# A change to a kernel

A Trainium2 kernel in raw Bass. Each change is traced through the code before it is run; then its result is given, and at the end why.

## The inputs

From the reference program:

~~~python
D_MODEL = 2048
BATCH = 1
SEQ = 256
DEPTH = 1
CTX_LEN = 256
GRID_W = 64
MIX_W = 2 * D_MODEL
SSD_W = MIX_W // 2
SSD_HEADS = 32
SSD_HEAD_DIM = SSD_W // SSD_HEADS
SSD_GROUPS = 8
SSD_STATE = 128
SSD_CHUNK = 128
CONV_W = 5
MLP_W = MIX_W - SSD_W
MLP_GROUPS = 16
MLP_GROUP_DIM = MLP_W // MLP_GROUPS
MLP_CHUNK = 128
GN = SSD_GROUPS * SSD_STATE
XBC_W = SSD_W + 2 * GN
DT_W = 2 * SSD_HEADS
IN_W = XBC_W + DT_W + SSD_W + 3 * MLP_W
EPS = 1e-6
DEPTH_2 = 2
N_EVEN = (DEPTH_2 + 1) // 2
N_ODD = DEPTH_2 // 2
A_HEAD_DIM = 64
A_HEADS = D_MODEL // 128
A_KV_HEADS = A_HEADS // 8
A_WIDTH = A_HEADS * A_HEAD_DIM
A_KV_WIDTH = A_KV_HEADS * A_HEAD_DIM
WINDOW = 128
A_BLOCK = 128
ROPE_THETA = 10000.0
B_HEAD_DIM = 128
B_HEADS = (D_MODEL // 2) // B_HEAD_DIM
B_WIDTH = B_HEADS * B_HEAD_DIM
B_CHUNK = 16
LB_FLOOR = 1e-30
C_HEAD_DIM = 128
C_HEADS = D_MODEL // C_HEAD_DIM
C_WIDTH = C_HEADS * C_HEAD_DIM
C_BLOCK = 128
EVEN_IN = sum(EVEN_SPLITS)
EVEN_MIX = A_WIDTH + B_WIDTH
def setup_inputs(seed=0):
    out = dict(first_inputs(seed))
    for name, value in second_inputs(seed + 1).items():
        if name != "x":
            out[name + "_2"] = value
    return out
def setup_inputs(seed=0):
    import zlib
    import numpy as np
    out = dict(_drawn_inputs(seed))
    spreads = {}
    factors = {'ctx': 4.622,
     'c_ctx': 4.426,
     'b_ada': 4.169,
     'g_post': 3.173,
     'conv_b': 8.0,
     'd_skip': 5.058,
     'g_ssd': 4.526,
     'g_v': 8.0,
     'b_s': 5.33,
     'g_mlp': 4.696,
     'ln_even_2': 4.652,
     'q_norm_a_2': 8.0,
     'k_norm_a_2': 8.0,
     'sinks_a_2': 7.825,
     'g_norm_b_2': 7.903,
     'ln_odd_2': 5.619}
    for name, (base, spread) in spreads.items():
        noise = np.random.default_rng([zlib.crc32(name.encode()), seed]).standard_normal(out[name].shape)
        drawn = base * np.exp(spread * noise) if base else spread * noise
        out[name] = __import__('jax').numpy.asarray(drawn.astype(out[name].dtype))
    for name, factor in factors.items():
        out[name] = (out[name] * factor).astype(out[name].dtype)
    return out
~~~

## The kernel

This version passes the check below. Parts that the changes do not touch are left out, as marked.

~~~python
import numpy as np
import concourse.bass as bass
from concourse import mybir
from contextlib import ExitStack
F32 = mybir.dt.float32
F32R = mybir.dt.float32r
ALU = mybir.AluOpType
ACT = mybir.ActivationFunctionType
AX = mybir.AxisListType
P = 128
D = 2048
KT = D // P
SEQ = 256
NT = SEQ // P
EPS = 1e-6
NCOL = 512
UPC = 8
# ... lines 18 to 25 left out
IN_W = XBC_W + DT_W + 4 * SSD_W
# ... lines 27 to 49 left out
CONST = [("ident", 128), ("le", 128), ("lt", 128), ("ge", 128), ("gt", 128), ("one", 128),
# ... lines 51 to 76 left out
PHASES = [
    ("B0", 1, "wide", 512), ("BD", 1, "pair", 320), ("B1", 1, "half", 256), ("X", 4, "wide", 512), ("C", 2, "feat", 512),
# ... lines 79 to 81 left out
    ("AK", 1, "tok", 256), ("AQ", 2, "tok", 512), ("BI", 2, "tok", 512), ("BG", 2, "tok", 512), ("AG", 2, "tok", 512),
    ("O2", 4, "tok", 512),
    ("CQ0", 1, "feat", 512), ("CK0", 1, "feat", 512), ("CV0", 1, "tok", 512),
    ("CR", 9, "quad", 512), ("CG", 4, "tok", 512), ("O3", 4, "tok", 512),
# ... lines 86 to 96 stand in the diff
    LOADS.insert(max(AW4, _at - (4 if _m < 14 else 0)), ("w", 0, _m))
EARLY, RING = 3, 7
def ada_slot(n):
    return n if n < EARLY else EARLY + (n - EARLY) % RING
# ... lines 101 to 141 left out
def two_blocks_kernel(nc, ins, out):
    chunk0, c = {}, 0
    before, told = {}, {}
    uses, tells = [0] * 4, [0] * 4
    for name, n, mode, _ in PHASES:
# ... lines 147 to 165 left out
    def at(name, kb, shape, dt=F32):
        t = nc.alloc_sbuf_tensor_at(name, shape, dt, offset=base + int(kb * 1024))
        return t
    RAW = at("raw", 0, [P, 4, 2, NCOL])
    RAW7 = at("raw_first", 128, [P, RING, 4, 2, 256])
    RAW3 = at("raw_early", 48, [P, EARLY, 4, 2, 256])
    ada_raw = lambda n: RAW3[:, n] if n < EARLY else RAW7[:, ada_slot(n) - EARLY]
    WHI = at("w_hi", 16, [P, 4, 2, NCOL], F32R)
    WLO = at("w_lo", 32, [P, 4, 2, NCOL], F32R)
    HHI = at("h_hi", 48, [P, 2, KT, SEQ], F32R)
    HLO = at("h_lo", 80, [P, 2, KT, SEQ], F32R)
    kb = 192
    CON = at("con", kb, [P, NCONST]); kb += NCONST * 4 / 1024
# ... lines 179 to 181 left out
    MOD = at("mod", kb, [P, 6, KT]); kb += 0.375
    ADAV = at("ada_v", kb, [P, 48, 2]); kb += 0.375
    STAT = at("stat", kb, [P, 64]); kb += 0.25
    DTV = at("dt", kb, [P, 4, 64]); kb += 1
    ACS = at("acs", kb, [P, 3, NT, 64]); kb += 1.5
    WCX = at("w_ctx", kb, [P, NT, 64]); kb += 0.5
    ART = at("acs_rows", kb, [64, SEQ]); kb += 1
    assert kb * 1024 + base <= nc.sbuf_usable_end, kb
    con = lambda n, r=P: CON[0:r, CAT[n]:CAT[n] + dict(CONST)[n]]
# ... lines 191 to 197 stand in the diff
    IDD = at("ident_pair", 126.5, [P, 64])
    SC = at("c_wide", 190, [P, KT, 32])
    HF = at("h_f", 186, [P, 2, 2 * SEQ])
    BT = at("bT", 112, [P, GROUPS, SEQ])
# ... lines 202 to 215 left out
    T = at("t", 96, [P, NT, D])
# ... lines 217 to 236 left out
    GNC = at("g_norm_b_col", kb2 + 0.5625, [P, 1])
# ... lines 238 to 276 left out
    OC = at("oc", 96, [P, NT, D])
    QF = at("cq", 160, [P, 2, 4, SEQ])
    KF = at("ck", 168, [P, 2, 4, SEQ])
# ... lines 280 to 283 left out
    ACC = [nc.alloc_psum_tensor(f"acc{b}", [P, 512], F32) for b in range(4)]
    SB = [nc.alloc_psum_tensor(f"side{b}", [P, 512], F32) for b in range(4)]
    ctx = ExitStack()
    with ctx:
        def sem(name):
# ... lines 289 to 295 stand in the diff
        hi_ready, lo_ready, unit_used = sem("hi_ready"), sem("lo_ready"), sem("unit_used")
        acc_done = [sem(f"acc_done{b}") for b in range(3)]
        acc_free = [sem(f"acc_free{b}") for b in range(4)]
        vec_ok, ada_done, ada_ok, mod_ok = sem("vec_ok"), sem("ada_done"), sem("ada_ok"), sem("mod_ok")
        pair_ok, zero_ok = sem("ident_pair_ok"), sem("zero_ok")
        h_ok = sem("h_ok")
        xt_in = gate_in + [x_in]
        act_seq, dve_seq = sem("act_seq"), sem("dve_seq")
        dtc_ok, dt_turned = sem("dtc_ok"), sem("dt_turned")
        z_ok, conv_ok, silu_ok, t_done, t_free = sem("z_ok"), sem("conv_ok"), sem("silu_ok"), sem("t_done"), sem("t_free")
        dtr_ok, dte_ok, dtl_ok, a_ok, cums_done, cums_ok = sem("dtr_ok"), sem("dte_ok"), sem("dtl_ok"), sem("a_ok"), sem("cums_done"), sem("cums_ok")
        xw_ok, st_done, st_free, bg_ok = sem("xw_ok"), sem("st_done"), sem("st_free"), sem("bg_ok")
        ws_in, gv_in = sem("ws_in"), sem("gv_in")
        v_ok, vstd_ok, vn_ok, sg_done, sg_ok = (sem(n) for n in ("v_ok", "vstd_ok", "vn_ok", "sg_done", "sg_ok"))
        gb_ok, yd_ok, cb_done, cbs_ok, yo_done, yo_used, masked, e_ok, m_ok, y_done, y_ok = (sem(n) for n in (
            "gb_ok", "yd_ok", "cb_done", "cbs_ok", "yo_done", "yo_used", "masked", "e_ok", "m_ok", "y_done", "y_ok"))
        t_ok, gate_ok, gate_free, tsq_ok, tstd_ok, tn_ok, h_turned, h_hi, h_lo = (sem(n) for n in (
            "t_ok", "gate_ok", "gate_free", "tsq_ok", "tstd_ok", "tn_ok", "h_turned", "h_hi", "h_lo"))
        yg_ok, ysq_ok, ystd_ok, yn_ok = (sem(n) for n in (
            "yg_ok", "ysq_ok", "ystd_ok", "yn_ok"))
        gg_done, gg_ok, osq_ok, o_ok, ostd_ok, x_ok = (sem(n) for n in (
            "gg_done", "gg_ok", "osq_ok", "o_ok", "ostd_ok", "x_ok"))
        nsq_ok, nrt_ok, rstd_ok = sem("norm_squares_ok"), sem("norm_root_ok"), sem("rstd_ok")
        rb_done, fs_ok = sem("rstd_rows_done"), sem("feat_scaled_ok")
        nb_in, hm_in, lb_sem, sig_ok, ki_ok, bq_ok = (sem(n) for n in (
            "nb_in", "hm_in", "lb_sem", "sig_ok", "ki_ok", "bq_ok"))
        wl_ok, at_done, at_ok, bi_ok = (sem(n) for n in (
            "wl_ok", "at_done", "at_ok", "bi_ok"))
        aq_ok, asq_ok, arms_ok, rope_ok, aq_turned, qt_ok = (sem(n) for n in (
            "aq_ok", "asq_ok", "arms_ok", "rope_ok", "aq_turned", "qt_ok"))
        sc_done, side_free, ms_ok, pe_ok, pt_done, pt_ok, pv_done, ya_ok = (sem(n) for n in (
            "sc_done", "side_free", "ms_ok", "p_exp_ok", "pt_done", "pt_ok", "pv_done", "ya_ok"))
        ob_done, obc_ok, obr_ok, y2_turned, y2_hi, yb_ok = (sem(n) for n in (
            "ob_done", "obc_ok", "obr_ok", "y2_turned", "y2_hi", "yb_ok"))
        y2_lo, aw_ok = sem("y2_lo"), sem("aw_ok")
        qk_ok, cv_ok, n3_ok, z_done, ab_ok, spm_ok, sum_done, w3_ok, oc_done, oc_ok = (sem(n) for n in (
            "qk_ok", "cv_ok", "n3_ok", "z_done", "ab_ok", "spm_ok", "sum_done", "w3_ok", "oc_done", "oc_ok"))
        zm_ok = sem("zm_ok")
        stored = sem("stored")
        rows_in = [sem(f"rows_in{x}") for x in range(2)]
        def full(eng, ph, j, b, i=0, step=1):
            if b == banks_of(ph, mode_of[ph], j)[-1]:
                last = 2 * UPC - 1 if ph == "B0" else (chunk0[ph] + j + 1) * UPC
# ... lines 339 to 344 stand in the diff
                self.eng, self.s, self.n, self.loop = eng, s, 0, None
            def __call__(self, ins):
                self.n += 1
                ins.then_inc(self.s, 1)
                at_ = self.n if self.loop is None else self.n + self.loop[0] * self.loop[1]
# ... lines 350 to 364 left out
        def split_steps(eng, one, ph, c, j, mid, evict, last=False, before_evict=3, start=3):
# ... lines 366 to 378 left out
        def _(sp):
            sp.dma_start(CON[:, 0:P], dram["const_a"][:, 0:P]).then_inc(con_in, 16)
            for i in range(4):
                sp.dma_start(XT[:, i // 2, i % 2 * 8:i % 2 * 8 + 8, :].rearrange("p k t -> p (k t)"), dram["x_cols"][i]).then_inc(xt_in[i], 16)
            for kind, e, u in LOADS:
                if kind == "ada":
# ... lines 385 to 387 left out
                    sp.dma_start(ada_raw(n).rearrange("p j h n -> p (j h n)"), dram["ada_units"][n]).then_inc(ada_in[ada_slot(n)], 16)
# ... lines 389 to 457 left out
            for q in range(4):
                for x in range(3):
                    load("CR", C3 + 3 * q + x, 0, "w_in_odd_2", x * D + q * NCOL, NCOL)
            run("CG", "w_in_odd_2", 3 * D)
# ... lines 462 to 468 left out
                sp.dma_start(out_t[:, t, 3 * NCOL:], X1[:, t, 3 * NCOL:]).then_inc(stored, 16)
            sp.wait_ge(stored, 96)
        @block.tensor
# ... lines 472 to 480 stand in the diff
                    bank = SB[1:3] if mode == "pair" else ACC
# ... lines 482 to 488 stand in the diff
                            for x, (l, r) in enumerate(passes(w, h)):
# ... lines 490 to 496 stand in the diff
                            nc.tensor.matmul(SB[0][:].rearrange("p (a t) -> p a t", a=2), w, HHI[:, :, kt, :],
                                             start=first and kk == 0, stop=last and kk == 1, skip_group_check=True)
                            o = nc.tensor.matmul(SB[0][0:64, :].rearrange("p (a t) -> p a t", a=2), w[:, 0:64], HLO[:, :, kt, :],
                                                 start=False, stop=last and kk == 1, skip_group_check=True)
                        done = [(0, o)]
                elif mode == "feat":
                    for b4 in range(4):
                        b = 2 * pair + b4 // 2
                        for kk in range(2):
                            kt = 2 * u + kk
                            w = (WHI[:, s, kk, b4 * P:(b4 + 1) * P], WLO[:, s, kk, b4 * P:(b4 + 1) * P])
                            h = (HHI[:, 0, kt, :], HLO[:, 0, kt, :])
# ... lines 509 to 514 left out
                else:
                    for t in ts:
                        b = 2 * pair + t
                        for kk in range(2):
                            kt = (2 * u + kk + turn) % KT
# ... lines 520 to 531 left out
            def chunk(ph, c, j, i=0, hooks={}, kt0=0, first=True, last=True, pair=None, mode=None, turn=0, ahead={}, split=False):
                mode = mode_of[ph] if mode is None else mode
                pair = pair_of(ph, j) if pair is None else pair
                for u in range(4 if split else UPC):
                    free = {}
# ... lines 537 to 547 left out
                    done = unit(ph, c, u, pair, first and u == 0, lastu, kt0, mode, turn, free=free)
                    done[-1][1].then_inc(unit_used, 1)
                    if u in hooks:
                        hooks[u]()
                if split:
                    for t in range(NT):
                        for u in range(4, UPC):
                            done = unit(ph, c, u, pair, False, u == UPC - 1, kt0, mode, turn, ts=(t,))
                            if t:
                                done[-1][1].then_inc(unit_used, 1)
                            if t == 0 and u in hooks:
                                hooks[u]()
# ... lines 560 to 604 stand in the diff
                pe.wait_ge(silu_ok, n + 1)
                if n >= 4:
                    pe.wait_ge(t_free, n - 3)
                elif cb == 0:
                    pe.wait_ge(dtc_ok, 1)
                elif cb < 3:
                    pe.wait_ge(z_ok, 4 + cb)
                for t in range(NT):
                    o = nc.tensor.transpose(SB[cb][:, t * P:(t + 1) * P], CV[:, cb, ZX + t * P:ZX + (t + 1) * P], con("ident"))
# ... lines 614 to 619 left out
                    o = nc.tensor.transpose(SB[cb][:, t * P:(t + 1) * P], v, con("ident"))
# ... lines 621 to 751 left out
            def turn_half(src, ok, n_ok, x, k0, prior):
# ... lines 753 to 758 left out
                for k in range(2):
                    for t in range(NT):
                        kt = 2 * x + k
                        o = nc.tensor.transpose(SB[b][:, k * SEQ + t * P:k * SEQ + (t + 1) * P], src[:, t, kt * P:(kt + 1) * P], con("ident"))
# ... lines 763 to 794 left out
                    o = nc.tensor.matmul(SB[3][:, t * P:(t + 1) * P], ST3[:, 12 + t:13 + t].to_broadcast([P, P]), con("ident"),
                                         start=True, stop=True)
# ... lines 797 to 827 left out
            def turn_q(n):
# ... lines 829 to 833 left out
                for y in range(2):
                    for t in range(NT):
                        pair = 2 * (n - (n > 2)) + y
                        src = KD[:, t, y].rearrange("p c e -> p (c e)") if n == 2 else AQ[:, t, pair * P:(pair + 1) * P]
                        o = nc.tensor.transpose(SB[n % 4][:, y * SEQ + t * P:y * SEQ + (t + 1) * P], src, con("ident"))
# ... lines 839 to 859 left out
                    o = nc.tensor.transpose(SB[2 + h % 2][:, k * P:(k + 1) * P], PA[:, h % 4, k * P:(k + 1) * P], con("ident"))
# ... lines 861 to 932 left out
            def stick_scores(h):
# ... lines 934 to 939 left out
                nc.tensor.matmul(b[:, 256:384], k[:, P:], q[:, P:], start=False, stop=True,
                                 skip_group_check=True).then_inc(z_done, 1)
            def stick_sums(h):
# ... lines 943 to 946 left out
                for s in parts:
                    o = nc.tensor.matmul(b[:, 128:256], NEG3[:, 1, :], s[:, 256:384], start=False, stop=True,
                                         skip_group_check=True)
# ... lines 950 to 990 left out
            chunk("O3", C3 + 16, 0, kt0=KT, hooks=beats3(16),
                  ahead={u: (lambda u=u: pe.wait_ge(y2_lo, 16 + u + 1)) for u in range(UPC)})
# ... lines 993 to 995 left out
        def _(act):
            seq = Seq(act, act_seq)
            def hi(c, u, n):
                act.wait_ge(raw_in[u % 4], (c * 2 + (u // 4 + 1)) * 16)
                if not (isinstance(c, int) and c * UPC + u < 4):
                    act.wait_ge(unit_used, c * UPC + (u - 3))
                act.copy(WHI[:, u % 4, :, 0:n], RAW[:, u % 4, :, 0:n]).then_inc(hi_ready, 1)
            act.dma_start(VT[:, 0, 0:32], dram["vecs"][:, 0:32]).then_inc(con_in, 16)
            act.wait_ge(con_in, 32)
            act.activation(VT[:, 0, 0:32], VT[:, 0, 0:32], ACT.Silu).then_inc(vec_ok, 1)
            act.wait_ge(vec_ok, 1)
            act.copy(SC[:, :, 0:2], VT[:, 0, 0:32].rearrange("p (s k) -> p k s", s=2)).then_inc(sc_ok, 1)
# ... lines 1008 to 1027 stand in the diff
                o.then_inc(hh_ok, 1)
            def z_out(z, bank):
                act.copy(grid(z)[:, :, 2:2 + GRID_W], rows(bank))
                act.copy(z[:, ZX + 2:ZX + 2 + SEQ], bank[:, SEQ:]).then_inc(z_ok, 1)
            def evict_pair():
                act.wait_ge(unit_used, 2 * UPC)
                for b in range(2):
                    z_out(ZB2[:, b, :], SB[1 + b])
                act.copy(DTC[:], SB[0][:]).then_inc(dtc_ok, 1)
            def evict_wide(n, c, i=0, ph="B0", j=0):
                for b in banks_of(ph, mode_of[ph], j):
                    full(act, ph, j, b, i)
                    if ph not in ("B0", "B1"):
# ... lines 1041 to 1046 left out
            def evict_feat(n, ph, j):
                for b4 in range(4):
# ... lines 1049 to 1053 left out
                    act.copy(grid(ZB[:, b4])[:, :, 2:2 + GRID_W], rows(ACC[b][:, (b4 % 2) * SEQ:(b4 % 2 + 1) * SEQ])).then_inc(z_ok, 1)
# ... lines 1055 to 1072 left out
            def dt_exp():
                act.wait_ge(dtr_ok, 2)
                act.activation(AW[:, 1], AW[:, 1], ACT.Exp, scale=-1.0).then_inc(dte_ok, 1)
                act.activation(AW[:, 2, 0], BCS[:, 64:128], ACT.Exp)
                act.wait_ge(dte_ok, 1)
                act.activation(AW[:, 1], AW[:, 1], ACT.Ln, bias=1.0).then_inc(dtl_ok, 1)
            def cum_out():
                act.wait_ge(cums_done, 1)
                s = SB[2][:, 0:128].rearrange("p (t h) -> p t h", t=NT)
                act.copy(ACS[:, 0], s).then_inc(cums_ok, 1)
                act.activation(ACS[:, 1], s, ACT.Copy, scale=-1.0).then_inc(cums_ok, 1)
# ... lines 1084 to 1090 left out
            def states_out(k):
                act.wait_ge(st_done, k * 2 + 1)
                for d in range(2):
                    act.wait_ge(st_done, k * 2 + d + 1)
                    act.copy(ST[:, d, bass.ds(k * 512, 512)], SB[d][:]).then_inc(st_free, 1)
            H = lambda f, *a: (lambda: f(*a))
            def first_hi(m):
                act.wait_ge(raw_in[m % 4], (m // 4 + 1) * 16)
                if m >= 4:
                    act.wait_ge(unit_used, m - 3)
                n = 320 if m % 2 else NCOL
                act.copy(WHI[:, m % 4, :, 0:n], RAW[:, m % 4, :, 0:n]).then_inc(hi_ready, 1)
            c1 = chunk0["B1"]
            act.activation(STAT[:, 62:63], con("ident")[:, 0:1], ACT.Sqrt)
# ... lines 1105 to 1113 stand in the diff
            act.wait_ge(zero_ok, 1)
            evict_wide(0, 0)
            for u in range(3):
# ... lines 1117 to 1120 left out
            X0, C0 = chunk0["X"], chunk0["C"]
            mid = {4 + cb: H(silu_b, 1, cb) for cb in range(4)}
            mid[3] = lambda: (silu_b(0, 2), dt_exp(), silu_b(0, 3))
            split_steps(act, hi, "X", X0, 0, mid, H(evict_wide, 8, X0, 0, "X", 0))
            split_steps(act, hi, "X", X0 + 1, 1, {3: cum_out, **{4 + cb: H(silu_x, 8 + cb, cb) for cb in range(4)}},
# ... lines 1126 to 1129 left out
                split_steps(act, hi, "X", i + (X0 + 2), 0, mid, H(evict_wide, i * 4 + 16, 0, i, "X", 2))
            def x_last(cb):
# ... lines 1132 to 1134 left out
                act.copy(XC[:, :, cb * P:(cb + 1) * P], s[:, 2:4]).then_inc(t_free, 1)
# ... lines 1136 to 1143 left out
            def v_out(j):
                for t in range(NT):
# ... lines 1146 to 1148 left out
                    act.activation(ACC[b][:], ACC[b][:], ACT.Square,
                                   accum_out=STAT[:, 16 + 4 * t + j:17 + 4 * t + j]).then_inc(v_ok, 1)
                    act.wait_ge(v_ok, 2 * j + t + 1)
                    act.sem_inc(acc_free[b], 1)
            def v_std():
                act.wait_ge(vstd_ok, 1)
                act.activation(STAT[:, 26:28], STAT[:, 24:26], ACT.Sqrt).then_inc(vstd_ok, 1)
# ... lines 1156 to 1180 left out
            def exps(g, r):
# ... lines 1182 to 1184 left out
                for d, k, o0, n in ((0, 0, 0, 256), (0, 1, 256, P), (1, 0, 640, P), (1, 1, 384, 256)):
                    o = act.activation(e[:, o0:o0 + n], e[:, o0:o0 + n], ACT.Exp,
                                       bias=ACS[:, 1, k, bass.ds(g * 4 + (32 * d + r), 1)])
# ... lines 1188 to 1235 left out
            def half_hi(dst, gname, x, k0):
                act.wait_ge(h_turned, 8 * k0 + x + 1)
                for k in range(2):
                    kt = 2 * x + k
                    act.activation(dst[:, kt, :], SB[x % 4][:, k * SEQ:(k + 1) * SEQ], ACT.Copy,
                                   scale=vec(gname, kt)).then_inc(h_hi, 1)
# ... lines 1242 to 1268 left out
            def o_out(r, ts=range(NT)):
                for t in ts:
# ... lines 1271 to 1274 left out
                    act.activation(DUMP[:], ACC[b][:], ACT.Square,
                                   accum_out=STAT[:, 16 + 4 * t + r:17 + 4 * t + r]).then_inc(osq_ok, 1)
# ... lines 1277 to 1290 left out
            def o_root(t):
                act.wait_ge(ostd_ok, 2 * t + 1)
                act.activation(STAT[:, 58 + t:59 + t], STAT[:, 56 + t:57 + t], ACT.Sqrt).then_inc(ostd_ok, 1)
# ... lines 1294 to 1300 left out
            def in_squares(L, q):
                for t in range(NT):
                    act.wait_ge(x_ok, 8 + 2 * q + t + 1 if L else X1_DONE[q])
                    n = 8 * L + 2 * q + t
                    act.wait_ge(nsq_ok, n + 4)
                    act.activation(D3[:], X1[:, t, q * NCOL:(q + 1) * NCOL], ACT.Square,
                                   accum_out=ST3[:, 4 * t + q:4 * t + q + 1]).then_inc(nsq_ok, 1)
            def in_root(L):
                act.wait_ge(nrt_ok, 2 * L + 4)
                act.activation(ST3[:, 10:12], ST3[:, 8:10], ACT.Sqrt).then_inc(nrt_ok, 1)
            first_half = lambda x: half_hi(HHI[:, 0], "ln_even_2", x, 2)
            hi(C2, 3, NCOL)
            for x in range(4):
                first_half(x)
            hi(C2, 4, NCOL)
# ... lines 1316 to 1329 left out
            def bf_out(hb):
                for y in range(2):
                    act.wait_ge(fs_ok, 4 * hb + y + 1)
                    half = lambda T_: T_[:, hb, 2 * y:2 * y + 2, :].rearrange("p h t -> p (h t)")
# ... lines 1334 to 1346 left out
            def att_wide(hb):
                n = hb * 9 + 8
                act.wait_ge(at_done, n + 1)
                act.copy(AT8[:, hb], SB[2 * (n % 2)][:].rearrange("p (h q) -> p h q", h=4)).then_inc(aw_ok, 1)
# ... lines 1351 to 1358 left out
            def tok_out(ph, j, dst, s, n):
                for t in range(NT):
                    b = 2 * pair_of(ph, j) + t
                    acc_wait(ph, j, b)
                    act.activation(dst[:, t, j * NCOL:(j + 1) * NCOL], ACC[b][:], ACT.Copy,
                                   scale=ST3[:, 12 + t:13 + t]).then_inc(s, 1)
# ... lines 1365 to 1417 left out
            def y_hi(x):
# ... lines 1419 to 1421 left out
                act.activation(HHI[:, 1, k0:k0 + 2, :], b, ACT.Copy,
                               scale=GNC[:, 0:1] if x < 4 else 1.0).then_inc(y2_hi, 1)
# ... lines 1424 to 1513 left out
            def gate3(j):
                for t in range(NT):
# ... lines 1516 to 1519 left out
                    act.activation(SG3[:, t], ACC[b][:], ACT.Silu, scale=ST3[:, 12 + t:13 + t]).then_inc(gate_ok, 1)
                    act.wait_ge(gate_ok, 2 * j + t + 25)
                    act.sem_inc(acc_free[b], 1)
            def y3_high(x):
                act.wait_ge(y2_turned, 8 + x + 1)
                act.copy(GHI[:, 2 * x:2 * x + 2, :].rearrange("p k t -> p (k t)"),
                         SB[2 + SIDE3_USER["turn", x] % 2][:]).then_inc(y2_hi, 1)
# ... lines 1527 to 1544 left out
            for j in range(4):
                split_steps(act, hi, "O3", C3 + 16 + j, j, {u: (lambda u=u: side3(8 * (16 + j) + u)) for u in range(3, 11)},
                            nothing, last=j == 3)
        @block.vector
        def _(dve):
            seq = Seq(dve, dve_seq)
            def lo(c, u, n):
                dve.wait_ge(hi_ready, c * UPC + (u + 1))
                dve.tensor_tensor(WLO[:, u % 4, :, 0:n], RAW[:, u % 4, :, 0:n],
# ... lines 1554 to 1572 stand in the diff
                                          VT[:, 1, b:b + 2].unsqueeze(2).to_broadcast([P, 2, 2]), ALU.add)
                seq(o)
                k = slice(2 * e, 2 * e + 2)
                for s in range(2):
                    dve.tensor_copy(MOD[:, 2 + s, k], ADAV[:, k, s])
                    o = dve.scalar_tensor_tensor(MOD[:, s, k], ADAV[:, 16 + 2 * e:18 + 2 * e, s], 1.0,
                                                 vec("g_pre", 2 * e, 2), ALU.add, ALU.mult)
# ... lines 1580 to 1595 stand in the diff
                    if n:
                        dve.wait_ge(gsum_done, n // 8)
                else:
                    dve.wait_ge(gate_used, n)
                for kk in range(2):
                    w, c_ = GS[:, n % 3, kk, :], vec("c", 2 * (n % 8) + kk)
                    if n % 8 == 0 and kk == 0:
                        seq(dve.tensor_scalar(GAC[:], w, c_, None, ALU.mult))
                        continue
                    o = dve.scalar_tensor_tensor(GAC[:], w, c_, GAC[:], ALU.mult, ALU.add)
                    if kk == 0:
                        seq(o)
                o.then_inc(gate_used, 1)
            def gate_col_out(q):
# ... lines 1610 to 1612 left out
                dve.tensor_tensor(MOD[:, 4, s_], MOD[:, 5, s_], vec("g_post", 4 * q, 4), ALU.mult).then_inc(mod_ok, 1)
# ... lines 1614 to 1630 left out
                return {s: (lambda s=s: beat(s)) for s in range(3, 11)}
            def halve(kt):
                dve.wait_ge(hh_ok, kt + 1)
                f = HF[:, kt % 2, :].rearrange("p (a t) -> p a t", a=2)
# ... lines 1635 to 1644 stand in the diff
                    lo(m // UPC, m % UPC, NCOL)
                    return
                dve.wait_ge(hi_ready, m + 1)
# ... lines 1648 to 1678 stand in the diff
            first_lo(14)
            first_lo(15)
            c1 = chunk0["B1"]
            for u in range(3):
                lo(c1, u, ncol_of["B1"])
            def conv(n, blk, cb, ctx=True):
# ... lines 1685 to 1695 left out
                dve.scalar_tensor_tensor(v[:, 0:end], z[:, 4:4 + end], w(4), v[:, 0:end], ALU.mult, ALU.add).then_inc(conv_ok, 1)
# ... lines 1697 to 1716 left out
            def dt_bias():
                dve.wait_ge(dt_turned, 1)
                dve.wait_ge(bc_in, 64)
                dve.tensor_tensor(AW[:, 0], SB[3][:, 0:256].rearrange("p (t h) -> p t h", t=4),
                                  BCS[:, 0:64].unsqueeze(1).to_broadcast([P, 4, 64]), ALU.add).then_inc(dtr_ok, 1)
# ... lines 1722 to 1745 left out
            split_steps(dve, lo, "X", X0, 0, mid, lambda: None)
# ... lines 1747 to 1755 left out
            split_steps(dve, lo, "X", X0 + 1, 1, mid, lambda: None)
# ... lines 1757 to 1760 left out
                split_steps(dve, lo, "X", i + (X0 + 2), 0, mid, lambda: None)
# ... lines 1762 to 1853 left out
            def half_lo(dst, hi_t, gname, x, k0):
                for k in range(2):
                    kt = 2 * x + k
# ... lines 1857 to 1875 left out
            def lower_bound():
# ... lines 1877 to 1882 left out
                dve.tensor_tensor(LBC[:, 2], LBC[:, 5], LBC[:, 0], ALU.subtract).then_inc(lb_sem, 1)
                dve.wait_ge(lb_sem, 3)
            def o_part(r, ts=range(NT)):
                for t in ts:
# ... lines 1887 to 1890 left out
                    if r < 2:
                        dve.tensor_copy(O[:, t, s], ACC[b][:]).then_inc(o_ok, 1)
                    else:
                        dve.wait_ge(gg_ok, r + 1)
                        dve.tensor_tensor(O[:, t, s], ACC[b][:], GG[:, s], ALU.mult).then_inc(o_ok, 1)
# ... lines 1896 to 1904 left out
            def o_mean(t):
                dve.wait_ge(osq_ok, 7 + t)
                seq(dve.tensor_reduce(STAT[:, 56 + t:57 + t], STAT[:, 16 + 4 * t:20 + 4 * t], AX.X, ALU.add))
                dve.tensor_scalar(STAT[:, 56 + t:57 + t], STAT[:, 56 + t:57 + t], 1.0 / D, EPS, ALU.mult,
                                  ALU.add).then_inc(ostd_ok, 1)
            def o_invert(t):
                dve.wait_ge(ostd_ok, 2 * t + 2)
                seq(dve.reciprocal(STAT[:, 58 + t:59 + t], STAT[:, 58 + t:59 + t]))
            def x_part(n):
                t, q = X1_ORDER[n]
                s_ = slice(q * NCOL, (q + 1) * NCOL)
                dve.scalar_tensor_tensor(X1[:, t, s_], O[:, t, s_], STAT[:, 58 + t:59 + t], XR[:, t, s_],
                                         ALU.mult, ALU.add).then_inc(x_ok, 1)
            def rstd(L):
                dve.wait_ge(nsq_ok, 8 * L + 12)
                seq(dve.tensor_reduce(ST3[:, 14:16], ST3[:, 0:8].rearrange("p (t q) -> p t q", t=NT), AX.X, ALU.add))
                dve.tensor_scalar(ST3[:, 8:10], ST3[:, 14:16], 1.0 / D, EPS, ALU.mult, ALU.add).then_inc(nrt_ok, 1)
                dve.wait_ge(nrt_ok, 2 * L + 5)
                dve.reciprocal(ST3[:, 12:14], ST3[:, 10:12]).then_inc(rstd_ok, 1)
            def rstd_rows(L):
                dve.wait_ge(rb_done, L + 1)
                seq(dve.tensor_copy(RB[:], SB[3][:, 0:SEQ]))
            twice = RB[:].unsqueeze(1).to_broadcast([P, 2, SEQ])
            C2 = chunk0["BF0"]
            first_half = lambda x: half_lo(HLO[:, 0], HHI[:, 0], "ln_even_2", x, 2)
# ... lines 1930 to 2199 left out
            def quad_scale(q, x):
# ... lines 2201 to 2203 left out
                for y in range(2):
                    b = 2 * pair_of(ph, j) + y
                    full(dve, ph, j, b)
                    dst, a = (QF, KF)[x][:, q % 2, 2 * y:2 * y + 2, :], ACC[b][:].rearrange("p (h t) -> p h t", h=2)
# ... lines 2208 to 2242 left out
                dve.tensor_tensor(flat(GLO), SB[2 + SIDE3_USER["turn", x] % 2][:], flat(GHI).bitcast(F32),
                                  ALU.subtract).then_inc(y2_lo, 1)
# ... lines 2245 to 2332 left out
def column_layouts(inputs):
    lay = np.ascontiguousarray
    get = lambda n: np.asarray(inputs[n])
    cols = lambda a: a.reshape(-1, P).T
# ... lines 2337 to 2345 left out
def unit_layouts(w_ada, w_in):
    lay = np.ascontiguousarray
    ada = w_ada[:, :2 * D].reshape(AW4, 4, P, 2, UPC, 256).transpose(4, 0, 2, 1, 3, 5)
    gate = w_ada[:, 2 * D:].reshape(UPC, 2, P, 4, NCOL).transpose(3, 0, 2, 1, 4)
    first = w_in.reshape(UPC, 2, P, IN_W).transpose(0, 2, 1, 3)
# ... lines 2351 to 2368 left out
~~~

## The check

Each version is built for the chip and then run in the instruction-level simulator with its race detector on. The run must end, and the outputs must be finite and agree with the reference within bounds. A version can fail by a data race, a semaphore race, a deadlock, NaN or inf, wrong values, a read of memory that it has not written, or a refusal by the build. The simulator fills memory that was never written with NaN and refuses most reads of bytes that still belong to an earlier tile.

## Change 1, to the kernel above

~~~diff
--- before.py
+++ after.py
@@ -86,11 +86,10 @@
 ]
 AW4 = 4
 PREFIX = [("ada", 0, v) for v in range(AW4)]
-PREFIX += [("cols", 0, 0), ("ada", 1, 0), ("ada", 1, 1), ("w", 0, 0), ("ada", 1, 2), ("ada", 1, 3), ("w", 0, 1), ("cols", 1, 0)]
-PREFIX += [("ada", 2, v) for v in range(AW4)] + [("w", 0, 2), ("cols", 2, 0)]
-for _e in range(3, UPC):
-    PREFIX += [("ada", _e, v) for v in range(AW4)] + [("w", 0, 2 * _e - 3), ("cols", _e, 0), ("w", 0, 2 * _e - 2)]
-PREFIX += [("w", 0, m) for m in range(13, 16)]
+PREFIX += [("cols", 0, 0), ("ada", 1, 0), ("half", 0, 0), ("ada", 1, 1), ("ada", 1, 2), ("w", 0, 0), ("ada", 1, 3), ("cols", 1, 0), ("w", 0, 1)]
+for _e in range(2, UPC - 1):
+    PREFIX += [("ada", _e, v) for v in range(AW4)] + [("w", 0, 2 * _e - 2), ("cols", _e, 0), ("w", 0, 2 * _e - 1)]
+PREFIX += [("ada", UPC - 1, v) for v in range(AW4)] + [("w", 0, m) for m in range(12, 16)]
 LOADS = [x for x in PREFIX if x[0] == "ada"]
 for _m in range(16):
     _at = len([x for x in PREFIX[:PREFIX.index(("w", 0, _m))] if x[0] in ("ada", "w")])
@@ -191,7 +190,7 @@
     vec = lambda n, k, w=1: VT[:, VEC[n][0], VEC[n][1] + k:VEC[n][1] + k + w]
     XT = at("x_T", 80, [P, 2, KT, SEQ])
     SQX = [at("x_squares_a", 112, [P, 8, SEQ]), at("x_squares_b", 72, [P, 8, SEQ])]
-    SSX = at("x_square_sums", 186, [P, 4, SEQ])
+    ONE = at("ones", 186, [P, P])
     RBX = at("x_rstd_rows", 184, [P, 2, SEQ])
     ADR = at("ada_rows", 120, [P, 2, NCOL])
     ADP = at("ada_parts", 124, [P, 4, 2])
@@ -289,7 +288,7 @@
             return ctx.enter_context(nc.semaphore(name))
         con_in, vec_in, x_in, bc_in = sem("con_in"), sem("vec_in"), sem("x_in"), sem("bc_in")
         sc_ok, xss_ok, xsum_done = sem("sc_ok"), sem("xss_ok"), sem("xsum_done")
-        xrow_done, xrow_ok, xr_ok = sem("xrow_done"), sem("xrow_ok"), sem("xr_ok")
+        w0_half, xrow_ok, xr_ok = sem("w0_half"), sem("xrow_ok"), sem("xr_ok")
         gate_in, gate_used, gsum_done = [sem(f"gate_in{x}") for x in range(3)], sem("gate_used"), sem("gsum_done")
         raw_in = [sem(f"raw_in{s}") for s in range(4)]
         ada_in, ada_used, hh_ok = [sem(f"ada_in{s}") for s in range(EARLY + RING)], sem("ada_used"), sem("hh_ok")
@@ -339,6 +338,8 @@
                 eng.wait_ge(unit_used, last if isinstance(i, int) and i == 0 else i * (step * UPC) + last)
             else:
                 eng.wait_ge(acc_done[b], told[ph, j][b] + 1 + i)
+        def ada_bank(e):
+            return SB[0] if e == 1 else SB[3]
         block = ctx.enter_context(nc.Block())
         class Seq:
             def __init__(self, eng, s):
@@ -472,9 +473,10 @@
         def _(pe):
             def passes(l, r):
                 return ((l[0], r[0]), (l[0], r[1]), (l[1], r[0]))
-            def unit(ph, c, u, pair, first, last, kt0=0, mode=None, turn=0, m=None, free={}, ts=range(NT)):
+            def unit(ph, c, u, pair, first, last, kt0=0, mode=None, turn=0, m=None, free={}, ts=range(NT), kks=range(2), mid={}):
                 mode, n = mode_of[ph] if mode is None else mode, ncol_of.get(ph, NCOL)
-                pe.wait_ge(lo_ready, (c * UPC + u if m is None else m) + 1)
+                if kks[-1]:
+                    pe.wait_ge(lo_ready, (c * UPC + u if m is None else m) + 1)
                 s = (u if m is None else m) % 4
                 done = []
                 if mode in ("wide", "half", "pair"):
@@ -482,7 +484,7 @@
                     for b in range(4 if mode == "wide" else 2):
                         if b in free:
                             pe.wait_ge(acc_free[b], free[b])
-                        for kk in range(2):
+                        for kk in kks:
                             kt = 2 * u + kk
                             w = (WHI[:, s, kk, b * P:(b + 1) * P], WLO[:, s, kk, b * P:(b + 1) * P])
                             h = (HHI[:, :, kt, :], HLO[:, :, kt, :])
@@ -490,7 +492,11 @@
                                 o = nc.tensor.matmul(bank[b][:].rearrange("p (a t) -> p a t", a=2), l, r,
                                                      start=first and kk == 0 and x == 0, stop=last and kk == 1 and x == 2)
                         done.append((b, o))
+                        if b in mid:
+                            mid[b]()
                     if mode == "pair":
+                        if m == 1:
+                            pe.wait_ge(mod_ok, 2)
                         for kk in range(2):
                             kt = 2 * u + kk
                             w = WHI[:, s, kk, 256:384]
@@ -560,45 +566,43 @@
             pe.wait_ge(con_in, 32)
             def ada(e, v):
                 n = AW4 * e + v
-                if v == 0 and e:
-                    pe.wait_ge(mod_ok, e)
+                if v == 0 and e >= 2:
+                    pe.wait_ge(mod_ok, e if e > 2 else 1)
+                if n == 0:
+                    pe.wait_ge(sc_ok, 3)
                 pe.wait_ge(ada_in[ada_slot(n)], ada_uses(n) * 16)
                 for j in range(4):
-                    o = nc.tensor.matmul(SB[3][32 * j:32 * j + 32, :], SC[:, 4 * v + j, :], ada_raw(n)[:, j],
+                    o = nc.tensor.matmul(ada_bank(e)[32 * j:32 * j + 32, :], SC[:, 4 * v + j, :], ada_raw(n)[:, j],
                                          start=v == 0, stop=v == AW4 - 1, tile_position=(0, 32 * j))
                 o.then_inc(ada_used, 1)
             def ada_turn(e):
                 pe.wait_ge(ada_ok, e + 1)
                 for k in range(4):
-                    o = nc.tensor.transpose(SB[3][:, k * P:(k + 1) * P], ADR[:, e % 2, k * P:(k + 1) * P], con("ident"))
+                    o = nc.tensor.transpose(ada_bank(e)[:, k * P:(k + 1) * P], ADR[:, e % 2, k * P:(k + 1) * P], con("ident"))
                 o.then_inc(ada_done, 1)
-            def x_sums():
-                pe.wait_ge(sc_ok, 3)
-                for a in range(2):
-                    pe.wait_ge(xss_ok, 2 * a + 2)
-                    for t in range(NT):
-                        for i in range(2):
-                            o = nc.tensor.matmul(ACC[0][:, 2 * a + t:2 * a + t + 1], SSX[:, 2 * a + i, t * P:(t + 1) * P],
-                                                 STAT[:, 63:64], start=i == 0, stop=i == 1)
+            def x_sums(i):
+                pe.wait_ge(xss_ok, i + 1)
+                for k in range(4):
+                    o = nc.tensor.matmul(ACC[1][:, i // 2 * SEQ:(i // 2 + 1) * SEQ], ONE[:], SQX[i % 2][:, k, :],
+                                         start=i == 0 and k == 0, stop=i % 2 == 1 and k == 3, skip_group_check=True)
                 o.then_inc(xsum_done, 1)
-            def x_rows():
-                pe.wait_ge(nrt_ok, 3)
-                for x in range(4):
-                    o = nc.tensor.matmul(ACC[1][:, x * P:(x + 1) * P], STAT[:, 12 + x:13 + x].to_broadcast([P, P]), con("ident"),
-                                         start=True, stop=True)
-                o.then_inc(xrow_done, 1)
-            x_sums()
-            x_rows()
+            for i in range(4):
+                x_sums(i)
             for kind, r, u in PREFIX:
                 if kind == "ada":
                     ada(r, u)
                 elif kind == "cols":
                     ada_turn(r)
+                elif kind == "half":
+                    pe.wait_ge(xrow_ok, 1)
+                    pe.wait_ge(w0_half, 2)
+                    pe.wait_ge(h_ok, 1)
+                    unit("B0", 0, 0, 0, True, False, m=0, kks=(0,))
                 else:
-                    if u == 0:
-                        pe.wait_ge(xrow_ok, 1)
                     pe.wait_ge(h_ok, u // 2 * 2 + 2)
-                    done = unit("BD" if u % 2 else "B0", 0, u // 2, 0, u < 2, u >= 14, m=u)
+                    kks = (1,) if u == 0 else range(2)
+                    mid = {0: lambda: ada_turn(UPC - 1)} if u == 12 else {}
+                    done = unit("BD" if u % 2 else "B0", 0, u // 2, 0, u == 1, u >= 14, m=u, kks=kks, mid=mid)
                     done[-1][1].then_inc(unit_used, 1)
             def turn_ctx_b(k, cb):
                 n = 4 * k + cb
@@ -1008,20 +1012,18 @@
             def x_squares(i):
                 act.wait_ge(xt_in[i], 16)
                 if i >= 2:
-                    act.wait_ge(xss_ok, i - 1)
+                    act.wait_ge(xsum_done, i - 1)
                 act.activation(SQX[i % 2][:], XT[:, i // 2, i % 2 * 8:i % 2 * 8 + 8, :], ACT.Square).then_inc(nsq_ok, 1)
             def x_root():
-                act.wait_ge(nrt_ok, 1)
-                act.activation(STAT[:, 8:12], STAT[:, 4:8], ACT.Sqrt).then_inc(nrt_ok, 1)
-            def x_rows_out():
-                act.wait_ge(xrow_done, 1)
-                act.copy(RBX[:].rearrange("p a t -> p (a t)"), ACC[1][:]).then_inc(xrow_ok, 1)
+                act.wait_ge(xsum_done, 4)
+                act.activation(RBX[:].rearrange("p a t -> p (a t)"), ACC[1][:], ACT.Sqrt, scale=1.0 / D,
+                               bias=STAT[:, 63:64]).then_inc(nrt_ok, 1)
             def modulate(kt):
                 act.wait_ge(xr_ok, kt + 1)
                 act.wait_ge(mod_ok, kt // 2 + 1)
                 if kt >= 2:
                     act.wait_ge(h_ok, kt - 1)
-                for dst in (HF[:, kt % 2, :].rearrange("p (a t) -> p a t", a=2), HHI[:, :, kt, :]):
+                for dst in (HHI[:, :, kt, :],) if kt < 2 else (HF[:, kt % 2, :].rearrange("p (a t) -> p a t", a=2), HHI[:, :, kt, :]):
                     for a in range(2):
                         o = act.activation(dst[:, a], XT[:, a, kt, :], ACT.Identity, scale=MOD[:, a, kt:kt + 1],
                                            bias=MOD[:, 2 + a, kt:kt + 1])
@@ -1105,9 +1107,13 @@
             for i in range(4):
                 x_squares(i)
             x_root()
-            x_rows_out()
             for e in range(UPC):
-                first_hi(2 * e)
+                if e:
+                    first_hi(2 * e)
+                else:
+                    act.wait_ge(raw_in[0], 16)
+                    act.copy(WHI[:, 0, 0, :], RAW[:, 0, 0, :]).then_inc(w0_half, 1)
+                    act.copy(WHI[:, 0, 1, :], RAW[:, 0, 1, :]).then_inc(hi_ready, 1)
                 modulate(2 * e)
                 modulate(2 * e + 1)
                 first_hi(2 * e + 1)
@@ -1554,19 +1560,20 @@
                                   WHI[:, u % 4, :, 0:n].bitcast(F32), ALU.subtract).then_inc(lo_ready, 1)
             dve.sem_inc(gate_free, 2)
             dve.memset(SC[:, :, 2:32], 0.0).then_inc(sc_ok, 1)
-            dve.memset(STAT[:, 63:64], 1.0).then_inc(sc_ok, 1)
+            dve.memset(ONE[:], 1.0)
+            dve.memset(STAT[:, 63:64], EPS).then_inc(sc_ok, 1)
             dve.wait_ge(con_in, 32)
             dve.tensor_tensor(IDD[:], con("ident")[:, 0:64], con("ident")[:, 64:128], ALU.add).then_inc(pair_ok, 1)
             def ada_out(e):
                 dve.wait_ge(ada_used, AW4 * e + AW4)
                 if e >= 2:
                     dve.wait_ge(ada_done, e - 1)
-                dve.tensor_copy(ADR[:, e % 2, :], SB[3][:]).then_inc(ada_ok, 1)
+                dve.tensor_copy(ADR[:, e % 2, :], ada_bank(e)[:]).then_inc(ada_ok, 1)
             def mod(e):
                 dve.wait_ge(ada_done, e + 1)
                 if e == 0:
                     dve.wait_ge(vec_in, 32)
-                strips = SB[3][:].rearrange("p (k j r) -> p k r j", k=4, j=4)[:, :, 0:2, :]
+                strips = ada_bank(e)[:].rearrange("p (k j r) -> p k r j", k=4, j=4)[:, :, 0:2, :]
                 seq(dve.tensor_reduce(ADP[:], strips, AX.X, ALU.add))
                 for h, b in ((0, 2 * e), (2, 16 + 2 * e)):
                     o = dve.tensor_tensor(ADAV[:, b:b + 2], ADP[:, h:h + 2],
@@ -1580,16 +1587,22 @@
                 o.then_inc(mod_ok, 1)
             def x_reduce(i):
                 dve.wait_ge(nsq_ok, i + 1)
-                dve.tensor_reduce(SSX[:, i, :], SQX[i % 2][:].rearrange("p k t -> p t k"), AX.X, ALU.add).then_inc(xss_ok, 1)
-            def x_mean():
-                dve.wait_ge(xsum_done, 1)
-                dve.tensor_scalar(STAT[:, 4:8], ACC[0][:, 0:4], 1.0 / D, EPS, ALU.mult, ALU.add).then_inc(nrt_ok, 1)
-                dve.wait_ge(nrt_ok, 2)
-                dve.reciprocal(STAT[:, 12:16], STAT[:, 8:12]).then_inc(nrt_ok, 1)
+                q = SQX[i % 2]
+                dve.tensor_tensor(q[:, 0:4], q[:, 0:4], q[:, 4:8], ALU.add).then_inc(xss_ok, 1)
+            def x_invert():
+                dve.wait_ge(nrt_ok, 1)
+                dve.reciprocal(RBX[:], RBX[:]).then_inc(xrow_ok, 1)
             def x_scale(kt):
                 if kt == 0:
                     dve.wait_ge(xrow_ok, 1)
                 dve.tensor_tensor(XT[:, :, kt, :], XT[:, :, kt, :], RBX[:], ALU.mult).then_inc(xr_ok, 1)
+            def x_mod(kt):
+                dve.wait_ge(xr_ok, kt + 1)
+                dve.wait_ge(mod_ok, 1)
+                for a in range(2):
+                    o = dve.tensor_scalar(HF[:, kt, a * SEQ:(a + 1) * SEQ], XT[:, a, kt, :], MOD[:, a, kt:kt + 1],
+                                          MOD[:, 2 + a, kt:kt + 1], ALU.mult, ALU.add)
+                seq(o)
             def gate_mac(n):
                 dve.wait_ge(gate_in[n % 3], (n // 3 + 2) * 16)
                 if n % 8 == 0:
@@ -1635,10 +1648,15 @@
                 dve.tensor_tensor(HLO[:, :, kt, :], f, HHI[:, :, kt, :].bitcast(F32), ALU.subtract).then_inc(h_ok, 1)
             for i in range(4):
                 x_reduce(i)
-            x_mean()
-            for kt in range(8):
+            x_invert()
+            for kt in range(6):
                 x_scale(kt)
             ada_out(0)
+            def w0_lo(kk):
+                dve.tensor_tensor(WLO[:, 0, kk, :], RAW[:, 0, kk, :], WHI[:, 0, kk, :].bitcast(F32),
+                                  ALU.subtract).then_inc(lo_ready if kk else w0_half, 1)
+            dve.wait_ge(w0_half, 1)
+            w0_lo(0)
             mod(0)
             def first_lo(m):
                 if m % 2 == 0:
@@ -1648,31 +1666,26 @@
                 sub = lambda dst, a: dve.tensor_tensor(dst, RAW[:, m % 4, :, a], WHI[:, m % 4, :, a].bitcast(F32), ALU.subtract)
                 sub(WLO[:, m % 4, :, 0:256], slice(0, 256))
                 sub(WHI[:, m % 4, :, 320:384], slice(256, 320)).then_inc(lo_ready, 1)
-            first_lo(0)
+            x_mod(0)
             halve(0)
+            dve.wait_ge(hi_ready, 1)
+            w0_lo(1)
+            x_mod(1)
             halve(1)
             first_lo(1)
-            ada_out(1)
-            mod(1)
-            x_scale(8)
-            x_scale(9)
-            first_lo(2)
-            halve(2)
-            halve(3)
-            ada_out(2)
-            mod(2)
-            x_scale(10)
-            x_scale(11)
-            for e in range(3, UPC):
-                first_lo(2 * e - 3)
+            for e in range(1, UPC - 1):
                 ada_out(e)
-                halve(2 * e - 2)
-                halve(2 * e - 1)
-                first_lo(2 * e - 2)
+                if e > 1:
+                    first_lo(2 * e - 1)
                 mod(e)
-                if e < 5:
-                    x_scale(6 + 2 * e)
-                    x_scale(7 + 2 * e)
+                if e < 6:
+                    x_scale(4 + 2 * e)
+                    x_scale(5 + 2 * e)
+                halve(2 * e)
+                halve(2 * e + 1)
+                first_lo(2 * e)
+            ada_out(7)
+            mod(7)
             first_lo(13)
             halve(14)
             halve(15)
~~~

### Trace

1. Inventory, in diff order.
- PREFIX: "half" added for unit 0, one `cols` entry fewer, unit order shifted; LOADS follows.
- `SSX` becomes `ONE` (186 KB, 0.5 KB).
- `xrow_done` becomes `w0_half`.
- `ada_bank`: SB[0] for e = 1, else SB[3].
- `unit` gains `kks`, `mid`, and a `mod_ok` wait for m = 1.
- PE: `ada` waits; `x_sums(i)` into ACC[1]; `x_rows` removed; unit 0 split; `ada_turn(7)` inside unit 12.
- ACT: `x_squares` waits on `xsum_done`; `x_root` writes RBX; `x_rows_out` removed; `modulate` skips HF for kt < 2; unit 0 copied by halves.
- DVE: `ONE` memset, STAT 63 becomes EPS, in-place `x_reduce`, `x_mean` replaced by `x_invert`, `x_mod` added, main order rewritten.

2. Sum of squares. `x_sums` sets `start=i == 0 and k == 0`. Does the second half of ACC[1] get a clean start? The Trainium skill's PSUM page states that the first matmul clears the written bits of the whole 2 KiB bank. Columns 0:256 are then set by i = 0 and added to by i = 1. Columns 256:512 still have clear bits, so i = 2, k = 0 overwrites them and i = 3 adds. Two bytes-sets share the bank but only one start is issued, so nothing is lost.

3. SQX reuse. ACT writes SQX[0] for i = 2 after `xsum_done` 1, meaning PE has read the i = 0 sums; i = 3 waits for 2. DVE's in-place add of i precedes `xss_ok` i+1, which PE awaited. Ordered both ways.

4. `ONE` and STAT 63. Who writes them before the first read? DVE memsets both before its first `x_reduce`, whose `xss_ok` PE awaits before reading `ONE`; ACT reads STAT 63 after `xsum_done` 4. `ONE` shares 186 KB with HF[0]. `x_mod(0)` writes HF after `x_invert`, which waited on `nrt_ok` 1, issued by `x_root` after `xsum_done` 4, so PE has finished with `ONE`.

5. RBX and ACC[1]. `x_root` computes sqrt(sum/D + EPS) from ACC[1] to RBX: ACT may read PSUM, and the bias is [P,1]. DVE inverts it in place and increments `xrow_ok`. PE's "half" waits `xrow_ok` 1 before unit 0 writes ACC[1]. Numerically this is the former rstd.

6. Banks of the ada rows. ada(0) uses SB[3], ada(1) SB[0], with no wait needed between them. ada(2,0) waits `mod_ok` 1, so mod(0) has read SB[3]; ada(3,0) waits 3, ada(7,0) waits 7. Unit 1 writes SB[0] as the pair side bank only after `pe.wait_ge(mod_ok, 2)`, after mod(1) has read SB[0]. `ada_turn(7)` waits `ada_ok` 8.

7. First trips for a cycle. PE: ada 0, cols 0, ada(1,0), then "half" needs `w0_half` 2 and `h_ok` 1. ACT copies half 0 (`w0_half` 1); DVE subtracts (2), runs mod(0), x_mod(0), halve(0). halve(0) needs `hh_ok` 1 from modulate(0), which needs `mod_ok` 1 and `xr_ok` 1, both given. Then `hi_ready` 1, w0_lo(1), x_mod(1), halve(1), first_lo(1). Unit 0's second half needs `lo_ready` 1 and `h_ok` 2. ada(1,3) gives `ada_used` 8, ada_out(1), cols 1, mod(1), then unit 1's SB[0] part. No cycle here.

8. A middle and the last trip. e = 3: DVE ada_out(3), first_lo(5), mod(3), x_scale 10 and 11, halve(6), halve(7), first_lo(6). PE w4 precedes cols 3 and needs `h_ok` 6, from halve(5) at e = 2; w5 needs the same. At the end unit 12 needs `h_ok` 14 (halve(13), e = 6) and `lo_ready` 13 (first_lo(12), e = 6). ada_out(7) needs `ada_used` 32, issued before w12. mod(7) needs `ada_done` 8 from the `mid` hook of bank 0; first_lo(13) and halves 14, 15 follow. This closes too.

9. Overlays. HLO and XT share 80 KB with equal shapes. halve(kt) writes HLO after `hh_ok` kt+1, so ACT's read of XT kt is over, and x_mod's read lies earlier on DVE with `seq(o)`. modulate(0) writes HHI over RAW3 after `mod_ok` 1, which follows `ada_used` 4, so units 0 to 2 are consumed. HF[0] is rewritten by modulate(2) after `h_ok` 1.

10. Semaphore totals, for the removed increments. `xss_ok` stays 4, `nsq_ok` 4, `xrow_ok` 1, `sc_ok` 3. What of `nrt_ok`? The version before had x_mean +1, x_root +1, and the reciprocal +1: 3 at the end of the prologue. Now `x_root` ends in `.then_inc(nrt_ok, 1)`, while `x_invert` increments `xrow_ok` only. The total is 1.

11. Later users of `nrt_ok`, untouched by the diff. `rstd(L)`: a `tensor_scalar` increments it, then `dve.wait_ge(nrt_ok, 2 * L + 5)`. `in_root(L)`: `act.wait_ge(nrt_ok, 2 * L + 4)`, then Sqrt and one increment. For L = 0 these fit a base of 3: DVE makes 4, ACT passes at 4 and makes 5, DVE passes at 5. With a base of 1, DVE makes 2; ACT waits for 4 and DVE for 5. ACT's next increment lies behind its own wait, and DVE's in the next `rstd`, behind its own wait.

12. Could an unseen line add the missing two? The old printed sequence reaches exactly 3 and the formulas continue at 4, so an extra increment would have upset the passing count. The calls of `rstd` and `in_root` are in omitted lines, but `tok_out` and `gate3` scale by ST3[:, 12 + t], which `rstd` produces.

13. Weighing. The prologue's new orders close, and no race or uninitialised read was found in it. The `nrt_ok` shortfall of two does not depend on the schedule: at the second layer's input norm, ACT and DVE are expected to wait for values nobody can produce. The forecast is a hang.

Verdict before the run: it deadlocks (chance of passing: 4 in 100).

### Result

The version deadlocked.

~~~text
DeadlockException: Deadlock detected!
simulate(): machine quiescent with 14 timeline(s) still parked — deadlock:
  Core 0: DVE waits for ACT, ACT waits for DVE.
  The program has branches, so an instruction said to be still to come may never run.
  Core 0: DVE is stuck at I-18702 (Reciprocal, kernel.py:1936): norm_root_ok (Sem205) is 2 and must be >= 5. ACT I-14763 (Activation, kernel.py:1316) would add 1, but ACT is stuck at it; 2 more instructions would add to it.
  Core 0: ACT is stuck at I-14763 (Activation, kernel.py:1316): norm_root_ok (Sem20
~~~

## Trying a fix

Steps 10 and 11 found this: `norm_root_ok`, `nrt_ok` in the code, stands at 2 where DVE's Reciprocal in `rstd(0)` needs 5. ACT's part of the message is cut; `in_root(0)` asks 4. Lowering both waits by two supplies the new base without dummy increments.

~~~diff
--- before.py
+++ after.py
@@ -1313,5 +1313,5 @@
                                    accum_out=ST3[:, 4 * t + q:4 * t + q + 1]).then_inc(nsq_ok, 1)
             def in_root(L):
-                act.wait_ge(nrt_ok, 2 * L + 4)
+                act.wait_ge(nrt_ok, 2 * L + 2)
                 act.activation(ST3[:, 10:12], ST3[:, 8:10], ACT.Sqrt).then_inc(nrt_ok, 1)
             first_half = lambda x: half_hi(HHI[:, 0], "ln_even_2", x, 2)
@@ -1933,5 +1933,5 @@
                 seq(dve.tensor_reduce(ST3[:, 14:16], ST3[:, 0:8].rearrange("p (t q) -> p t q", t=NT), AX.X, ALU.add))
                 dve.tensor_scalar(ST3[:, 8:10], ST3[:, 14:16], 1.0 / D, EPS, ALU.mult, ALU.add).then_inc(nrt_ok, 1)
-                dve.wait_ge(nrt_ok, 2 * L + 5)
+                dve.wait_ge(nrt_ok, 2 * L + 3)
                 dve.reciprocal(ST3[:, 12:14], ST3[:, 10:12]).then_inc(rstd_ok, 1)
             def rstd_rows(L):
~~~

From a base of 1, `rstd(0)` makes 2, `in_root(0)` passes and makes 3, and `rstd(0)` passes at 3. For L = 1 the counts are 4 and 5, as the patched formulas ask. The hang came well past the prologue, which speaks for its new order. What remains is a left-out line that counts on `nrt_ok` or on STAT column 63 as 1.0, or wrong values in the end; both look unlikely. Chance of passing: 88 in 100.

The patched version passed the check.

The run confirms the forecast: with `rstd` waiting for 2 * L + 3 and `in_root` for 2 * L + 2, the check ends and the outputs agree within bounds. The patched version was not run on a chip. This cures the fault: each wait again follows the increment whose data it needs. It gives up no part of the change, and the printed lines show no further wait that counted on the old base.

## Why change 1 failed

The deciding rule comes from the code: an absolute threshold must be no higher than the count that can be reached before its wait passes. Before the change, `x_mean` and `x_root` raised `nrt_ok` to 3 in the prologue, and the two later formulas were written for that base.

A chip would hang as well (not run); the Trainium skill's page on debugging hangs lists unsatisfiable semaphore waits as a cause.

The trace in hindsight. The forecast of a hang was right, and steps 10 and 11 decided it. Step 12 inferred from counts that left-out lines add nothing to `nrt_ok` before the waits, and from the later use of ST3[:, 12 + t] that the helpers are called; the printed value settles the first doubt, and the two stuck instructions, which lie in `rstd` and `in_root`, settle the second. The prologue checks in steps 2 to 9 named no second fault, and the patched version, which differs from the failing one only in the two thresholds, agrees with them under the simulator.

To carry over. When a change adds, removes or redirects increments on a semaphore that later code waits on by absolute value, recount the total at the end of the changed part and test every later threshold against it, including those outside the diff.
